# A change to a kernel

A Trainium2 kernel in Tile for eight cores. Each change is traced through the code before it is run; then its result is given, and at the end why.

## The inputs

From the reference program:

~~~python
D_MODEL = 1024
BATCH = 1
SEQ = 512
DEPTH = 1
CHUNK = 64
N_MEM = 256
EPS = 1e-6
NEG_INF = -1e30
N_NORMS = 6
BRANCH_DIM = D_MODEL // 2
N_BRANCH = 3
HEAD_DIM = 64
A_Q_HEADS = BRANCH_DIM // HEAD_DIM
A_KV_HEADS = 2
A_GROUP = A_Q_HEADS // A_KV_HEADS
A_Q_DIM = A_Q_HEADS * HEAD_DIM
A_KV_DIM = A_KV_HEADS * HEAD_DIM
WINDOW = 128
WINDOW_CHUNKS = WINDOW // CHUNK
ATT_BLOCK = 128
SGU_CHUNK = 128
SGU_GROUPS = 4
SGU_DIM = BRANCH_DIM
SGU_GROUP_DIM = SGU_DIM // SGU_GROUPS
POOL_WINDOWS = (2, 4, 8, 16)
POOL_GROUPS = 4
POOL_DIM = BRANCH_DIM
POOL_GROUP_DIM = POOL_DIM // POOL_GROUPS
IN_SIZES = (A_Q_DIM, A_KV_DIM, A_KV_DIM, SGU_DIM, SGU_DIM, POOL_DIM, N_BRANCH * D_MODEL)
IN_DIM = A_Q_DIM + 2 * A_KV_DIM + 2 * SGU_DIM + POOL_DIM + N_BRANCH * D_MODEL
MEM_HEADS = 4
MEM_HEAD_DIM = 128
MEM_DIM = MEM_HEADS * MEM_HEAD_DIM
D_FF = 4 * D_MODEL
kernel_name = "hybrid_gated_parallel_streaming_trunk"
_drawn_inputs = setup_float32
def setup_float32(seed: int = 0) -> dict:
    key = jax.random.key(0)
    ks = jax.random.split(key, 20)
    f32 = jnp.float32
    def dense(k, shape, fan_in):
        return jax.random.normal(k, shape, f32) * (fan_in ** -0.5)
    return {
        "x": jax.random.normal(ks[0], (BATCH, SEQ, D_MODEL), f32),
        "mem": jax.random.normal(ks[1], (BATCH, N_MEM, D_MODEL), f32),
        "g_norm": 1.0 + 0.1 * jax.random.normal(ks[2], (DEPTH, N_NORMS, D_MODEL), f32),
        "g_mem": 1.0 + 0.1 * jax.random.normal(ks[3], (DEPTH, D_MODEL), f32),
        "w_in": dense(ks[4], (DEPTH, D_MODEL, IN_DIM), D_MODEL),
        "attn_sinks": 0.5 * jax.random.normal(ks[5], (DEPTH, A_Q_HEADS), f32),
        "w_spatial": dense(ks[6], (DEPTH, SGU_GROUPS, SGU_CHUNK, SGU_CHUNK), SGU_CHUNK),
        "b_spatial": 1.0 + 0.1 * jax.random.normal(ks[7], (DEPTH, SGU_GROUPS, SGU_CHUNK), f32),
        "g_sgu": 1.0 + 0.1 * jax.random.normal(ks[8], (DEPTH, SGU_DIM), f32),
        "w_pool": dense(ks[9], (DEPTH, POOL_GROUPS, POOL_GROUP_DIM, POOL_GROUP_DIM), POOL_GROUP_DIM),
        "pool_scale": 1.0 + 0.1 * jax.random.normal(ks[10], (DEPTH, POOL_DIM), f32),
        "w_branch": dense(ks[11], (DEPTH, N_BRANCH, BRANCH_DIM, D_MODEL), BRANCH_DIM),
        "w_out": dense(ks[12], (DEPTH, D_MODEL, D_MODEL), D_MODEL),
        "w_q_mem": dense(ks[13], (DEPTH, D_MODEL, MEM_DIM), D_MODEL),
        "w_kv_mem": dense(ks[14], (DEPTH, D_MODEL, 2 * MEM_DIM), D_MODEL),
        "w_o_mem": dense(ks[15], (DEPTH, MEM_DIM, D_MODEL), MEM_DIM),
        "w_up": dense(ks[16], (DEPTH, D_MODEL, D_FF), D_MODEL),
        "w_down": dense(ks[17], (DEPTH, D_FF, D_MODEL), D_FF),
    }
def setup_float32(seed=0):
    import zlib
    import numpy as np
    out = dict(_drawn_inputs(seed))
    spreads = {}
    factors = {'attn_sinks': 23.983}
    for name, (base, spread) in spreads.items():
        noise = np.random.default_rng([zlib.crc32(name.encode()), seed]).standard_normal(out[name].shape)
        drawn = base * np.exp(spread * noise) if base else spread * noise
        out[name] = __import__('jax').numpy.asarray(drawn.astype(out[name].dtype))
    for name, factor in factors.items():
        out[name] = (out[name] * factor).astype(out[name].dtype)
    return out
def setup_inputs():
    return {k: jnp.asarray(v).astype(jnp.bfloat16) for k, v in setup_float32(0).items()}
~~~

## The kernel

This version passes the check below.

~~~python
import concourse.bass as bass
from concourse import mybir
A8 = ("core_a", "core_b", "hbm")
A4 = ("core_a", "core_b")
BF = mybir.dt.bfloat16
F32R = mybir.dt.float32r
F32 = mybir.dt.float32
ACT = mybir.ActivationFunctionType
OP = mybir.AluOpType
AX = mybir.AxisListType
ENG = mybir.EngineType
G = [list(range(8))]
EPS = 1e-6
NEG = -1e30
def input_shard_spec():
    return {
        "attn_sinks": (None, A8),
        "w_spatial": (None, A4, None, None),
        "b_spatial": (None, A4, None),
        "g_sgu": (None, A8),
        "w_branch": (None, None, None, A8),
        "w_out": (None, A8, None),
        "w_kv_mem": (None, None, A8),
        "w_up": (None, None, A8),
        "w_down": (None, A8, None),
    }
def kernel(tc, ins, outs):
    nc = tc.nc
    with tc.sbuf_pool(name="sb", bufs=1) as sb, tc.sbuf_pool(name="wk", bufs=2) as wk, \
            tc.psum_pool(name="ps", bufs=5) as ps, tc.psum_pool(name="pt", bufs=2) as pt, \
            tc.psum_pool(name="pw", bufs=1) as pwp:
        xch = dict(
            sstA=sb.tile([128, 8, 4], F32, name="sstA", tag="sstA"),
            ycA=sb.tile([128, 8, 256], BF, name="ycA", tag="ycA"),
            ybA=sb.tile([128, 8, 256], BF, name="ybA", tag="ybA"),
            yaA=sb.tile([128, 8, 256], BF, name="yaA", tag="yaA"),
            kvA=sb.tile([128, 8, 256], BF, name="kvA", tag="kvA"),
            hfA0=sb.tile([128, 8, 128], BF, name="hfA0", tag="hfA0"),
            hfA2=sb.tile([128, 8, 128], BF, name="hfA2", tag="hfA2"),
            hfA1=sb.tile([128, 8, 256], BF, name="hfA1", tag="hfA1"),
            eA0=sb.tile([128, 8, 256], BF, name="eA0", tag="eA0"),
            eA1=sb.tile([128, 8, 256], BF, name="eA1", tag="eA1"),
            dA0=sb.tile([128, 8, 256], BF, name="dA0", tag="dA0"),
            dA1=sb.tile([128, 8, 128], BF, name="dA1", tag="dA1"),
            dA2=sb.tile([128, 8, 128], BF, name="dA2", tag="dA2"),
            oA=sb.tile([128, 8, 512], BF, name="oA", tag="oA"),
        )
        names = list(xch)
        with tc.collective(replica_groups=G, shared_outs=[t[:] for t in xch.values()], sems=len(names)) as cc:
            def exch(nm, src, **kw):
                dst, sem = xch[nm][:], cc.sems[names.index(nm)]
                inc = cc.remote_dma_broadcast_einops(dst, src, remote_sem=sem, **kw)
                cc.wait_inc(sem, inc, acquire=[dst])
            with tc.manual_schedule(engines={ENG.PE, ENG.Activation, ENG.DVE, ENG.Pool, ENG.SP}):
                body(tc, nc, ins, ins["x"][0], outs[0], sb, wk, ps, pt, pwp, xch, exch)
AG = "R p f -> S p R f"
def body(tc, nc, ins, x, out, sb, wk, ps, pt, pwp, xch, exch):
    te, ve, se, ge, sp = nc.tensor, nc.vector, nc.scalar, nc.gpsimd, nc.sync
    def T(shape, dt, name, tag=None):
        return sb.tile(shape, dt, name=name, tag=tag or name)
    def W(shape, dt, name, tag, bufs=None):
        return wk.tile(shape, dt, name=name, tag=tag, **({"bufs": bufs} if bufs else {}))
    def P(name, dt=F32, cols=512):
        return ps.tile([128, cols], dt, name=name, tag="mm")
    def PT(name, dt=BF, cols=1024):
        return pt.tile([128, cols], dt, name=name, tag="tr")
    def after(dma, inst):
        tc.add_manual_dep(dma.ins, inst.ins.name,
                          mybir.DependencyInfo(mybir.DependencyClass.Sync, mybir.DependencyReason.DATA), reason="pace")
        return dma
    xt = T([128, 4, 1024], BF, "xt", "b1")
    gv_in = T([128, 128], BF, "gv_in")
    se.dma_start(out=gv_in[0:48, :], in_=ins["g_norm"][0].rearrange("j (k p) -> (j k) p", p=128))
    for i in range(4):
        sp.dma_start(out=xt[:, i, :], in_=x[i * 128:(i + 1) * 128, :])
    psc_in = T([4, 128], BF, "psc_in")
    se.dma_start(out=psc_in[:], in_=ins["pool_scale"][0].rearrange("(g p) -> g p", p=128))
    gmem = T([128, 8], BF, "gmem")
    pid = sp.partition_id()
    kvh = pid // 4
    win_v = ins["w_in"][0].rearrange("(k p) c -> p k c", p=128)
    wsv = T([128, 8, 64], BF, "wsv")
    wqk = T([128, 8, 128], BF, "wqk")
    wvc = T([128, 8, 128], BF, "wvc")
    wsu = T([128, 8, 64], BF, "wsu")
    wg = T([128, 8, 384], BF, "wg", "b3")
    def load_in(dst, col, n=64):
        return sp.dma_start(out=dst, in_=win_v[:, :, bass.ds(col, n)])
    load_in(wsv[:], pid * 64 + 1280)
    load_in(wqk[:, :, 0:64], pid * 64)
    load_in(wqk[:, :, 64:128], kvh * 64 + 512)
    load_in(wsu[:], pid * 64 + 768)
    load_in(wvc[:, :, 0:64], kvh * 64 + 640)
    load_in(wvc[:, :, 64:128], pid * 64 + 1792)
    for n in (0, 2):
        load_in(wg[:, :, n * 128:(n + 1) * 128], pid * 128 + (2304 + 1024 * n), 128)
    wpl = T([128, 4, 128], BF, "wpl")
    sp.dma_start(out=wpl[:], in_=ins["w_pool"][0].rearrange("g c d -> c g d"))
    wb = ins["w_branch"][0]
    wb2 = T([128, 4, 128], BF, "wb2")
    sp.dma_start(out=wb2[:], in_=wb[2].rearrange("(g c) d -> c g d", c=128))
    se.preload_act_table_set("exp_and_others")
    ident_f = T([128, 128], F32, "ident_f")
    ge.memset(ident_f[:], 0.0)
    ge.affine_select(out=ident_f[:], in_=ident_f[:], compare_op=OP.not_equal, fill=1.0, base=0,
                     pattern=[[-1, 128]], channel_multiplier=1)
    dts = T([128, 128], F32, "dts")
    ge.iota(dts[:], pattern=[[1, 128]], base=0, channel_multiplier=-1, allow_small_or_imprecise_dtypes=True)
    tp1 = T([128, 128], F32, "tp1")
    ge.iota(tp1[:], pattern=[[1, 128]], base=1, channel_multiplier=0, allow_small_or_imprecise_dtypes=True)
    sink = T([128, 1], BF, "sink")
    ge.dma_start(out=sink[:], in_=ins["attn_sinks"][0].partition_broadcast(128))
    mask = T([128, 2, 256], BF, "mask")
    ge.memset(mask[:], 0.0)
    ge.memset(mask[0:64, :, 192:256], NEG)
    ge.memset(mask[64:128, 1, 0:64], NEG)
    ge.memset(mask[:, 0, 0:128], NEG)
    gsgu = T([128, 64], BF, "gsgu")
    ge.dma_start(out=gsgu[:], in_=ins["g_sgu"][0].partition_broadcast(128))
    wsp = T([128, 128], BF, "wsp")
    ge.dma_start(out=wsp[:], in_=ins["w_spatial"][0, 0])
    bsp = T([1, 128], BF, "bsp")
    ge.dma_start(out=bsp[:], in_=ins["b_spatial"][0])
    ge.dma_start(out=gmem[:], in_=ins["g_mem"][0].rearrange("(p k) -> p k", k=8))
    wz = T([128, 512], BF, "wz")
    ve.memset(wz[:], 0.5)
    pwm = [pwp.tile([128, 512], F32, name="pwm", tag="pwm")]
    def warm(n, cols=512):
        for _ in range(n):
            te.matmul(pwm[0][:, 0:cols], wz[:, 0:128], wz[:, 0:cols], start=True, stop=True)
    warm(5)
    ones_f = T([128, 128], F32, "ones_f")
    ve.memset(ones_f[:], 1.0)
    nhalf = T([128, 4], F32, "nhalf")
    ve.memset(nhalf[:], -0.5)
    epst = T([128, 1], F32, "epst")
    ve.memset(epst[:], EPS)
    ones = T([1, 64], BF, "ones")
    ve.memset(ones[:], 1.0)
    wtab = T([128, 4, 2], F32, "wtab")
    for gi in range(4):
        ve.memset(wtab[:, gi, 0:1], float(2 << gi))
        ve.memset(wtab[:, gi, 1:2], 1.0 / (2 << gi))
    wsel = T([128, 2], F32, "wsel")
    ident = T([128, 128], BF, "ident")
    ve.tensor_copy(ident[:], ident_f[:])
    gcol = T([128, 52], F32, "gcol")
    rtp = T([128, 128], F32, "rtp")
    ve.reciprocal(rtp[:], tp1[:])
    ones_r = T([128, 128], F32R, "ones_r")
    ve.tensor_copy(ones_r[:], ones_f[:])
    pairm = T([128, 128], F32, "pairm")
    ve.tensor_copy(pairm[:, 0:64], ident_f[:, 64:128])
    ve.tensor_add(pairm[:, 0:64], pairm[:, 0:64], ident_f[:, 0:64])
    ve.tensor_copy(pairm[:, 64:128], pairm[:, 0:64])
    def gc(j):
        return gcol[:, j * 8:j * 8 + 8]
    hT = T([128, 8, 512], BF, "hT", "b2")
    msx = T([128, 4], F32, "msx")
    rs = T([128, 4], F32, "rs")
    dg = T([128, 4, 128], F32R, "dg")
    rsB = T([128, 512], F32, "rsB")
    def sq(i):
        junk = W([128, 1024], BF, f"jx{i}", "junk")
        se.activation(junk[:], xt[:, i, :], ACT.Square, scale=1.0 / 32, accum_out=msx[:, i:i + 1])
    def xT(i):
        tp = PT(f"tpx{i}")
        for k in range(8):
            te.transpose(tp[:, k * 128:(k + 1) * 128], xt[:, i, k * 128:(k + 1) * 128], ident[:])
        return tp
    def xT3():
        tp, tpb = PT("tpx3"), P("tpx3b", BF, 1024)
        for k in (5, 6, 7, 0, 1, 2, 3, 4):
            te.transpose((tp if k < 5 else tpb)[:, k * 128:(k + 1) * 128], xt[:, 3, k * 128:(k + 1) * 128], ident[:])
        return tp, tpb
    def xev(i, tp, lo, hi):
        ve.tensor_tensor(out=hT[:, lo:hi, i * 128:(i + 1) * 128],
                         in0=tp[:, lo * 128:hi * 128].rearrange("p (k t) -> p k t", k=hi - lo),
                         in1=gc(0)[:, lo:hi].unsqueeze(2).broadcast_to([128, hi - lo, 128]), op=OP.mult)
    def row_factor(i):
        s2 = slice(i, i + 2)
        ge.tensor_scalar(out=msx[:, s2], in0=msx[:, s2], scalar1=EPS, scalar2=None, op0=OP.add)
        ge.tensor_tensor(out=rs[:, s2], in0=msx[:, s2], in1=nhalf[:, s2], op=OP.pow)
    def diag(eng, i):
        eng.tensor_scalar(out=dg[:, i, :], in0=ident_f[:], scalar1=rs[:, i:i + 1], scalar2=None, op0=OP.mult)
    def rsrow(i):
        te.matmul(prs[i // 2][:, 0:256], ones_r[:], dg[:, i:i + 2, :].rearrange("p i t -> p (i t)"), start=True, stop=True)
    def sv(i):
        for k in range(8):
            te.matmul(psv[:, i * 64:i * 64 + 64], hT[:, k, i * 128:(i + 1) * 128], wsv[:, k, :], start=k == 0, stop=k == 7)
    for i in range(4):
        if i == 0:
            tpg = PT("tpg")
            te.transpose(tpg[:, 0:48], gv_in[0:48, :], ident[0:48, 0:48])
            ve.tensor_copy(gcol[:, 0:48], tpg[:, 0:48])
        tp = xT(i) if i < 3 else xT3()
        sq(i)
        if i < 3:
            xev(i, tp, 0, 8)
        else:
            xev(i, tp[0], 0, 5)
            for k in range(5, 8):
                se.activation(hT[:, k, 384:512], tp[1][:, k * 128:(k + 1) * 128], ACT.Copy, scale=gcol[:, k:k + 1])
        if i == 1:
            row_factor(0)
            diag(ge, 0)
            diag(ge, 1)
    row_factor(2)
    bandE = T([128, 128], BF, "bandE")
    bandD = T([128, 128], BF, "bandD")
    bandF = T([128, 128], BF, "bandF")
    tri = T([128, 128], F32, "tri")
    wm = T([128, 1], F32, "wm")
    tmpc = T([128, 128], F32, "tmpc")
    ge.tensor_copy(wsel[:], wtab[:, bass.ds(ge.partition_id() // 2, 1), :])
    ge.tensor_scalar(out=tri[:], in0=dts[:], scalar1=0.0, scalar2=None, op0=OP.is_ge)
    tmpd = T([128, 128], F32, "tmpd")
    ge.tensor_scalar(out=tmpd[:], in0=dts[:], scalar1=wsel[:, 0:1], scalar2=None, op0=OP.is_lt)
    ge.tensor_mul(tri[:], tri[:], tmpd[:])
    ge.tensor_scalar(out=wm[:], in0=wsel[:, 0:1], scalar1=-128.0, scalar2=None, op0=OP.add)
    ge.tensor_scalar(out=tmpd[:], in0=tri[:], scalar1=wsel[:, 1:2], scalar2=None, op0=OP.mult)
    ge.tensor_sub(bandD[:], tmpd[:], ident_f[:])
    ge.tensor_scalar(out=bandE[:], in0=dts[:], scalar1=wm[:], scalar2=wsel[:, 1:2], op0=OP.is_lt, op1=OP.mult)
    ge.tensor_scalar(out=tmpc[:], in0=rtp[:], scalar1=wsel[:, 1:2], scalar2=None, op0=OP.max)
    ge.tensor_mul(tmpc[:], tmpc[:], tri[:])
    ge.tensor_sub(bandF[:], tmpc[:], ident_f[:])
    psv = P("psv")
    prs = [P(f"prs{h}") for h in range(2)]
    pqk = [P(f"pqk{h}") for h in range(2)]
    def qk(h):
        for k in range(8):
            te.matmul(pqk[h][:, 0:256], wqk[:, k, :], hT[:, k, h * 256:h * 256 + 256], start=k == 0, stop=k == 7)
    sv(0)
    sv(1)
    qk(0)
    rsrow(0)
    qk(1)
    diag(ve, 2)
    diag(ve, 3)
    rsrow(2)
    qT = T([64, 512], BF, "qT")
    kT = T([64, 512], BF, "kT")
    svf = T([128, 4, 64], F32, "svf")
    sv2 = T([128, 256], F32, "sv2")
    svv = svf[:].rearrange("p t c -> p (t c)")
    GC, GA = 0.7978845608028654, 0.044715 ** 0.5
    gv = T([128, 4, 64], F32, "gv")
    gvv = gv[:].rearrange("p t c -> p (t c)")
    gsq = T([128, 4, 64], F32, "gsq")
    sst = T([128, 4], F32, "sst")
    rs8 = T([128, 4], F32, "rs8")
    se.copy(qT[:, 0:256], pqk[0][0:64, 0:256])
    se.copy(rsB[:, 0:256], prs[0][:, 0:256])
    ve.tensor_scalar(out=rs8[:], in0=rs[:], scalar1=0.125, scalar2=None, op0=OP.mult)
    ve.tensor_mul(kT[:, 0:256], pqk[0][64:128, 0:256], rsB[64:128, 0:256])
    se.copy(qT[:, 256:512], pqk[1][0:64, 0:256])
    se.copy(rsB[:, 256:512], prs[1][:, 0:256])
    ve.tensor_mul(kT[:, 256:512], pqk[1][64:128, 0:256], rsB[64:128, 256:512])
    pss = [P(f"pss{i}") for i in range(2)]
    def scores(n):
        o = pss[n // 2][:, (n % 2) * 256:(n % 2) * 256 + 256]
        te.matmul(o, ident[:], mask[:, 0 if n == 0 else 1, :], start=True, stop=False)
        q = qT[:, n * 128:(n + 1) * 128]
        if n == 0:
            te.matmul(o[:, 128:256], q, kT[:, 0:128], start=False, stop=True)
        else:
            te.matmul(o, q, kT[:, (n - 1) * 128:(n + 1) * 128], start=False, stop=True)
    scores(0)
    scores(1)
    sv(2)
    sv(3)
    scores(2)
    scores(3)
    def sgu_gelu():
        ve.scalar_tensor_tensor(out=sv2[:], in0=sv2[:], scalar=1.0, in1=svv, op0=OP.add, op1=OP.mult)
        se.activation(sv2[:], sv2[:], ACT.Tanh, scale=GC)
    pvc = P("pvc")
    for tt in range(4):
        for k in range(8):
            te.matmul(pvc[:, tt * 128:(tt + 1) * 128], hT[:, k, tt * 128:(tt + 1) * 128], wvc[:, k, :], start=k == 0, stop=k == 7)
    nsink = T([128, 1], F32, "nsink")
    ve.tensor_scalar(out=nsink[:], in0=sink[:], scalar1=-1.0, scalar2=None, op0=OP.mult)
    sinkf = T([128, 1], F32, "sinkf")
    ve.tensor_copy(sinkf[:], sink[:])
    mx = T([128, 4], F32, "mx")
    negm = T([128, 4], F32, "negm")
    pa = T([128, 4, 256], BF, "pa")
    sm = T([128, 4], F32, "sm")
    es = T([128, 4], F32, "es")
    rden = T([128, 4], F32, "rden")
    def softmax_max(i):
        s2 = slice(2 * i, 2 * i + 2)
        ve.tensor_reduce(out=mx[:, s2], in_=pss[i][:].rearrange("p (n k) -> p n k", n=2), axis=AX.X, op=OP.max)
        ve.tensor_mul(mx[:, s2], mx[:, s2], rs8[:, s2])
        ve.tensor_scalar(out=negm[:, s2], in0=mx[:, s2], scalar1=-1.0, scalar2=nsink[:], op0=OP.mult, op1=OP.min)
    def softmax_exp(i):
        s2 = slice(2 * i, 2 * i + 2)
        for n in (2 * i, 2 * i + 1):
            se.activation(pa[:, n, :], pss[i][:, (n % 2) * 256:(n % 2) * 256 + 256], ACT.Exp,
                          scale=rs8[:, n:n + 1], bias=negm[:, n:n + 1], accum_out=sm[:, n:n + 1])
        se.activation(es[:, s2], negm[:, s2], ACT.Exp, bias=sinkf[:])
    gsh = T([128, 64], BF, "gsh")
    gvg = T([128, 4, 64], F32, "gvg")
    vc = T([128, 4, 128], BF, "vc")
    suf = T([128, 256], F32, "suf")
    su2 = T([128, 256], F32, "su2")
    uT2 = T([128, 256], F32, "uT2")
    paT = T([128, 4, 2, 128], BF, "paT")
    paTf = paT[:].rearrange("p n k q -> p (n k q)")
    tpa = [PT(f"tpa{i}") for i in range(2)]
    pv_ = P("pv")
    ya = T([128, 256], BF, "ya")
    def vc_evac(i):
        ve.tensor_tensor(out=vc[:, i:i + 2, :], in0=pvc[:, i * 128:(i + 2) * 128].rearrange("p (t c) -> p t c", t=2),
                         in1=rs[:, i:i + 2].unsqueeze(2).broadcast_to([128, 2, 128]), op=OP.mult)
    def softmax_scale(i):
        s2 = slice(2 * i, 2 * i + 2)
        ve.tensor_add(sm[:, s2], sm[:, s2], es[:, s2])
        ve.reciprocal(rden[:, s2], sm[:, s2])
        for n in (2 * i, 2 * i + 1):
            ve.tensor_scalar(out=pa[:, n, :], in0=pa[:, n, :], scalar1=rden[:, n:n + 1], scalar2=None, op0=OP.mult)
    def paT_mm(i):
        for n in (2 * i, 2 * i + 1):
            for kh in range(2):
                if n == 0 and kh == 0:
                    continue
                j = (n % 2) * 2 + kh
                te.transpose(tpa[i][:, j * 128:(j + 1) * 128], pa[:, n, kh * 128:(kh + 1) * 128], ident[:])
    def paT_evac(i):
        lo = 128 if i == 0 else 0
        return ve.tensor_copy(paTf[:, i * 512 + lo:i * 512 + 512], tpa[i][:, lo:512])
    def pvm(i):
        for n in (2 * i, 2 * i + 1):
            o = pv_[64 * i:64 * i + 64, (n % 2) * 128:(n % 2) * 128 + 128]
            if n:
                te.matmul(o, vc[:, n - 1, 0:64], paT[:, n, 0, :], start=True, stop=False)
            te.matmul(o, vc[:, n, 0:64], paT[:, n, 1, :], start=n == 0, stop=True)
    gth = T([128, 3, 512], F32, "gth")
    gate = T([128, 3, 512], BF, "gate")
    pgs = {}
    def gate_mm(n, lo=0, hi=8):
        if n not in pgs:
            pgs[n] = P(f"pg{n}")
        for k in range(lo, hi):
            te.matmul(pgs[n][:], wg[:, k, n * 128:(n + 1) * 128], hT[:, k, :], start=k == 0, stop=k == 7)
    def gate_act(n):
        ve.tensor_mul(gth[:, n, :], pgs[n][:], rsB[:])
        se.activation(gate[:, n, :], gth[:, n, :], ACT.Tanh, scale=0.5)
    wspT = T([128, 128], BF, "wspT")
    rsg = T([128, 4], F32, "rsg")
    rsg2 = T([128, 4], F32, "rsg2")
    vn = T([128, 4, 64], BF, "vn")
    def warm_gate(lo, hi):
        if 0 not in pgs:
            pgs[0] = pwp.tile([128, 512], F32, name="pg0", tag="pwm")
        gate_mm(0, lo, hi)
    def pool_mm():
        for n in range(4):
            o = pp[64 * (n // 2):64 * (n // 2) + 64, (n % 2) * 128:(n % 2) * 128 + 128]
            te.matmul(o, vc[:, n, 64:128], (bandF if n == 0 else bandD)[:], start=True, stop=n == 0)
            if n:
                te.matmul(o, vc[:, n - 1, 64:128], bandE[:], start=False, stop=True)
    wbd = T([128, 2, 8, 128], BF, "wbd")
    load_in(wg[:, :, 128:256], pid * 128 + (2304 + 1024), 128)
    sp.dma_start(out=wbd[0:64], in_=wb[0:2].rearrange("b (r c) d -> c b r d", c=64))
    mt_ = T([128, 2, 1024], BF, "mt")
    sp.dma_start(out=mt_[:], in_=ins["mem"][0].rearrange("(i p) c -> p i c", p=128))
    wkv = T([128, 8, 128], BF, "wkv")
    sp.dma_start(out=wkv[:], in_=ins["w_kv_mem"][0].rearrange("(p k) c -> p k c", k=8))
    softmax_max(0)
    softmax_exp(0)
    ve.tensor_tensor(out=svf[:], in0=psv[:, 0:256].rearrange("p (t c) -> p t c", t=4),
                     in1=rs[:].unsqueeze(2).broadcast_to([128, 4, 64]), op=OP.mult)
    se.activation(sv2[:], svv, ACT.Square, scale=GA)
    softmax_max(1)
    softmax_exp(1)
    sgu_gelu()
    softmax_scale(0)
    warm_gate(0, 2)
    paT_mm(0)
    vc_evac(0)
    ve.scalar_tensor_tensor(out=gvv, in0=sv2[:], scalar=1.0, in1=svv, op0=OP.add, op1=OP.mult)
    se.activation(gsq[:], gv[:], ACT.Square)
    ge.tensor_scalar(out=gsh[:], in0=gsgu[:], scalar1=0.5, scalar2=None, op0=OP.mult)
    ge.tensor_mul(gvg[:], gv[:], gsh[:].unsqueeze(1).broadcast_to([128, 4, 64]))
    paT_evac(0)
    for tt in (2, 3):
        se.activation(vc[:, tt, :], pvc[:, tt * 128:(tt + 1) * 128], ACT.Copy, scale=rs[:, tt:tt + 1])
    softmax_scale(1)
    sst_ev = ve.tensor_reduce(out=sst[:], in_=gsq[:], axis=AX.X, op=OP.add)
    exch("sstA", sst[:], repeat=AG)
    sstA = xch["sstA"]
    ge.tensor_copy(wbd[64:128], wbd[0:64])
    psu = P("psu")
    for k in range(8):
        for th in range(2):
            te.matmul(psu[64 * th:64 * th + 64, 0:256], wsu[:, k, :], hT[:, k, th * 256:th * 256 + 256],
                      start=k == 0, stop=k == 7)
    warm_gate(2, 4)
    pvm(0)
    paT_mm(1)
    tps = PT("tps")
    te.transpose(tps[:, 0:128], wsp[:], ident[:])
    te.transpose(tps[:, 128:132], psc_in[:], ident[0:4, 0:4])
    for th in range(2):
        hp = slice(64 * th, 64 * th + 64)
        if th == 1:
            paT_evac(1)
        ve.tensor_mul(suf[hp, :], psu[hp, 0:256], rsB[hp, th * 256:th * 256 + 256])
    se.activation(su2[:], suf[:], ACT.Square, scale=GA)
    pp = P("pp")
    pool_mm()
    warm_gate(4, 6)
    pvm(1)
    yc = T([128, 256], BF, "yc")
    se.copy(yc[:], pp[:, 0:256])
    ya_ev = se.copy(ya[:], pv_[:, 0:256])
    exch("yaA", ya[:], repeat=AG)
    yaA = xch["yaA"]
    exch("ycA", yc[:], repeat=AG)
    ycA = xch["ycA"]
    ve.tensor_copy(wspT[:], tps[:, 0:128])
    ve.tensor_copy(gcol[:, 48:52], tps[:, 128:132])
    ve.memset(wspT[64:128, 0:64], 0.0)
    ve.scalar_tensor_tensor(out=su2[:], in0=su2[:], scalar=1.0, in1=suf[:], op0=OP.add, op1=OP.mult)
    se.activation(su2[:], su2[:], ACT.Tanh, scale=GC)
    ve.tensor_reduce(out=rsg[:], in_=sstA[:].rearrange("p r f -> p f r"), axis=AX.X, op=OP.add)
    ve.tensor_scalar(out=rsg[:], in0=rsg[:], scalar1=0.25 / 512, scalar2=EPS, op0=OP.mult, op1=OP.add)
    ge.tensor_tensor(out=rsg2[:], in0=rsg[:], in1=nhalf[:], op=OP.pow)
    ge.tensor_mul(wb2[:], wb2[:], gcol[:, 48:52].unsqueeze(2).broadcast_to([128, 4, 128]))
    warm_gate(6, 8)
    gate_act(0)
    pwm[0] = pwp.tile([128, 512], F32, name="pwm2", tag="pwm")
    wos = T([128, 1024], BF, "wos")
    after(sp.dma_start(out=wos[:], in_=ins["w_out"][0]), ya_ev)
    xr = T([128, 512], BF, "xr")
    for h in range(2):
        sp.dma_start(out=xr[64 * h:64 * h + 64, :], in_=x[bass.ds(pid * 64, 64), h * 512:(h + 1) * 512])
    gb = [T([128, 512], BF, f"gb{j}") for j in range(3)]
    def load_gb(j):
        for h in range(2):
            sp.dma_start(out=gb[j][64 * h:64 * h + 64, :],
                         in_=ins["g_norm"][0, 2 * j + 1, h * 512:(h + 1) * 512].partition_broadcast(64))
    load_gb(0)
    tpw = PT("tpw")
    for g in range(4):
        te.transpose(tpw[:, g * 128:(g + 1) * 128], wpl[:, g, :], ident[:])
    gate_mm(2)
    wplT = T([128, 4, 2, 2, 64], BF, "wplT")
    for cp in range(2):
        se.copy(wplT[:, :, :, cp, :], tpw[:, 0:512].rearrange("p (g r c) -> p g r c", g=4, r=2))
    ve.tensor_mul(vn[:], gvg[:], rsg2[:].unsqueeze(2).broadcast_to([128, 4, 64]))
    ve.scalar_tensor_tensor(out=uT2[:], in0=su2[:], scalar=1.0, in1=suf[:], op0=OP.add, op1=OP.mult)
    gate_act(2)
    psp = P("psp")
    for th in range(2):
        o = psp[64 * th:64 * th + 64, 0:256]
        te.matmul(o.rearrange("p (n j) -> p n j", n=2), ones[:], bsp[:].unsqueeze(1).broadcast_to([1, 2, 128]), start=True, stop=False)
        for n in range(2):
            te.matmul(o[:, n * 128:n * 128 + 128], vn[:, 2 * th + n, :], wspT[:], start=False, stop=n == 1)
    yb = T([128, 256], BF, "yb")
    yb_ev = ve.scalar_tensor_tensor(out=yb[:], in0=psp[:, 0:256], scalar=0.5, in1=uT2[:], op0=OP.mult, op1=OP.mult)
    exch("ybA", yb[:], repeat=AG)
    ybA = xch["ybA"]
    wq = T([128, 8, 512], BF, "wq", "b1")
    wq_ld = sp.dma_start(out=wq[:], in_=ins["w_q_mem"][0].rearrange("(k p) c -> p k c", p=128))
    wom = T([128, 4, 1024], BF, "wom")
    after(wq_ld, yb_ev)
    sp.dma_start(out=wom[:], in_=ins["w_o_mem"][0].rearrange("(k p) c -> p k c", p=128))
    load_gb(1)
    mg = [T([128, 512], BF, f"mg{i}") for i in range(3)]
    mgb = T([128, 4, 8, 16], BF, "mgb")
    def branch(b, yA, w, last=False):
        pb = [P(f"pb{b}{th}") for th in range(2)]
        for R in range(8):
            for th in range(2):
                hp = slice(64 * th, 64 * th + 64)
                te.matmul(pb[th][:, 0:256], w[hp, R, :], yA[hp, R, :], start=R == 0, stop=R == 7)
        for th in range(2):
            sl = slice(th * 256, th * 256 + 256)
            ve.scalar_tensor_tensor(out=mg[b][:, sl], in0=gate[:, b, sl], scalar=1.0, in1=pb[th][:, 0:256],
                                    op0=OP.add, op1=OP.mult)
            if last:
                ve.tensor_tensor(out=mgb[:, :, 4 * th:4 * th + 4].rearrange("p q s j -> p s q j"),
                                 in0=mg[b][:, sl].rearrange("p (s q j) -> p s q j", s=4, q=4),
                                 in1=mg[2][:, sl].rearrange("p (s q j) -> p s q j", s=4, q=4), op=OP.add)
    branch(0, yaA, wbd[:, 0])
    wpb = T([128, 8, 128], BF, "wpb")
    for hf in range(2):
        pw = P(f"pw{hf}")
        for q in range(4):
            R = hf * 4 + q
            te.matmul(pw[:, q * 128:(q + 1) * 128], wplT[:, R // 2, R % 2, :, :].rearrange("p a c -> p (a c)"),
                      wb2[:, R // 2, :], start=True, stop=True)
        se.copy(wpb[:, hf * 4:hf * 4 + 4, :].rearrange("p r d -> p (r d)"), pw[:])
    gate_mm(1)
    gate_act(1)
    branch(2, ycA, wpb)
    ve.tensor_add(mg[2][:], mg[0][:], mg[2][:])
    se.preload_act_table_set("natural_log_exp_and_others")
    branch(1, ybA, wbd[:, 1], last=True)
    def partial_out(nm, terms, dst, scale, widths):
        dn = T([128, 8 * 512], BF, f"dn{nm}", "b3")
        c0 = 0
        for c, wd in enumerate(widths):
            d = dn[:, 8 * c0:8 * (c0 + wd)].rearrange("p (h q f) -> p h q f", h=2, q=4)
            for q0 in (0, 2):
                pds = [P(f"pd{nm}{c}{q}") for q in (q0, q0 + 1)]
                for m, (l, w) in enumerate(terms):
                    for q, pd in zip((q0, q0 + 1), pds):
                        for h in range(2):
                            te.matmul(pd[:, h * wd:h * wd + wd], l(q), w[:, h * 512 + c0:h * 512 + c0 + wd],
                                      start=m == 0 and h == 0, stop=m == len(terms) - 1 and h == 1)
                src = [pd[:, 0:2 * wd].rearrange("p (h f) -> p h f", h=2) for pd in pds]
                ve.tensor_scalar(out=d[:, :, q0, :], in0=src[0], scalar1=scale, scalar2=None, op0=OP.mult)
                se.activation(d[:, :, q0 + 1, :], src[1], ACT.Copy, scale=scale)
            exch(f"{dst}{c}", d.rearrange("p h q f -> p (h q) f"), rearrange="R (S j) q f -> S (q j) R f")
            c0 += wd
    def sum_parts(nm, dst, widths):
        pz = P(nm)
        c0 = 0
        for c, wd in enumerate(widths):
            for R in range(8):
                te.matmul(pz[:, c0:c0 + wd], ident[:], xch[f"{dst}{c}"][:, R, :], start=R == 0, stop=R == 7)
            c0 += wd
        return pz
    partial_out("y", [(lambda q: mgb[:, q].rearrange("p s j -> p (s j)"), wos)], "eA", 0.5, (256, 256))
    def exp_ln(r, src, bias):
        se.activation(r, src, ACT.Ln, scale=1.0 / 1024, bias=bias)
        se.activation(r, r, ACT.Exp, scale=-0.5)
    def sums(nm, cols, n):
        pr = P(f"pr{nm}")
        te.matmul(pr[:, 0:n], pairm[:], cols, start=True, stop=True)
        return pr
    def square_sum(nm, src, acc):
        junk = W([128, 512], BF, f"j{nm}", "junk5")
        se.activation(junk[:], src, ACT.Square, accum_out=acc)
    xs_ = T([128, 1], F32, "xs_")
    xx = T([128, 1], F32, "xx")
    square_sum("xr", xr[:], xs_[:])
    pxx = sums("xx", xs_[:], 1)
    ve.tensor_copy(xx[:], pxx[:, 0:1])
    msm = T([128, 2], F32, "msm")
    rsm = T([128, 2], F32, "rsm")
    mT = T([128, 8, 256], BF, "mT")
    dgm = T([128, 2, 128], F32R, "dgm")
    for i in range(2):
        tp = PT(f"tpm{i}")
        mv = mt_[:, i, :].rearrange("t (p k) -> t k p", k=8)
        for k in range(8):
            te.transpose(tp[:, k * 128:(k + 1) * 128], mv[:, k, :], ident[:])
        ve.tensor_tensor(out=mT[:, :, i * 128:(i + 1) * 128], in0=tp[:].rearrange("p (k t) -> p k t", k=8),
                         in1=gmem[:].unsqueeze(2).broadcast_to([128, 8, 128]), op=OP.mult)
        junk = W([128, 1024], BF, f"jm{i}", "junk")
        se.activation(junk[:], mt_[:, i, :], ACT.Square, scale=1.0 / 32, accum_out=msm[:, i:i + 1])
    ge.tensor_scalar(out=msm[:], in0=msm[:], scalar1=EPS, scalar2=None, op0=OP.add)
    ge.tensor_tensor(out=rsm[:], in0=msm[:], in1=nhalf[:, 0:2], op=OP.pow)
    y1 = sum_parts("y1", "eA", (256, 256))
    def rowproj(nm, lhs, w, nk):
        o = P(nm)
        for k in range(nk):
            for h in range(2):
                te.matmul(o[64 * h:64 * h + 64, :], lhs[:, k, :], w[:, k, h * 512:(h + 1) * 512],
                          start=k == 0, stop=k == nk - 1)
        return o
    def residual_norm(nm, y, g, xin, xx, xo, gj, dst, each=None, fill=0, mid=None, mid2=None):
        s = T([128, 3], F32, f"s{nm}")
        r = T([128, 2], F32, f"r{nm}")
        w = T([128, 4], F32, f"w{nm}")
        u = W([128, 512], F32, f"u{nm}", "rt")
        ju = W([128, 512], F32, f"ju{nm}", "ju")
        square_sum(f"{nm}0", y, s[:, 0:1])
        ve.tensor_scalar(out=w[:, 0:1], in0=xx, scalar1=1.0 / 1024, scalar2=EPS, op0=OP.mult, op1=OP.add)
        ve.tensor_scalar(out=w[:, 1:2], in0=xx, scalar1=-1.0, scalar2=None, op0=OP.mult)
        ve.tensor_mul(u[:], y, g[:])
        warm(2)
        p0 = sums(f"{nm}0", s[:, 0:1], 1)
        if mid:
            mid()
        else:
            warm(3)
        square_sum(f"{nm}1", u[:], s[:, 1:2])
        ve.scalar_tensor_tensor(out=ju[:], in0=u[:], scalar=2.0, in1=xin[:], op0=OP.mult, op1=OP.mult, accum_out=s[:, 2:3])
        exp_ln(r[:, 0:1], p0[:, 0:1], epst[:])
        if mid2:
            se.copy(rsmB[:], pkv[:, 256:512])
        p1 = sums(f"{nm}1", s[:, 1:3], 2)
        warm(fill)
        tot = T([128, 2], F32, f"tot{nm}")
        ve.tensor_copy(tot[:], p1[:, 0:2])
        ve.scalar_tensor_tensor(out=w[:, 2:3], in0=tot[:, 0:1], scalar=r[:, 0:1], in1=tot[:, 1:2], op0=OP.mult, op1=OP.add)
        ve.scalar_tensor_tensor(out=w[:, 2:3], in0=w[:, 2:3], scalar=r[:, 0:1], in1=w[:, 1:2], op0=OP.mult, op1=OP.max)
        exp_ln(r[:, 1:2], w[:, 2:3], w[:, 0:1])
        if mid2:
            mid2()
        ve.scalar_tensor_tensor(out=xo[:], in0=u[:], scalar=r[:, 0:1], in1=xin[:], op0=OP.mult, op1=OP.add)
        hb = W([128, 512], BF, f"hb{nm}", "hb")
        ve.tensor_scalar(out=hb[:], in0=xo[:], scalar1=r[:, 1:2], scalar2=None, op0=OP.mult)
        tp = PT(f"tp{nm}")
        for j in range(4):
            te.transpose(tp[:, j * 128:(j + 1) * 128], hb[:, j * 128:(j + 1) * 128], ident[:])
        for h in range(2):
            ve.tensor_tensor(out=dst[:, 4 * h:4 * h + 4, :],
                             in0=tp[:, 0:512].rearrange("p (j h t) -> p h j t", j=4, h=2)[:, h],
                             in1=gc(gj)[:, 4 * h:4 * h + 4].unsqueeze(2).broadcast_to([128, 4, 64]), op=OP.mult)
            if each:
                each(h)
        ve.tensor_sub(w[:, 3:4], w[:, 2:3], w[:, 1:2])
        return w[:, 3:4]
    x1 = T([128, 512], F32, "x1")
    hmT = T([128, 8, 64], BF, "hmT")
    pkv = P("pkv")
    rsmB = T([128, 256], F32, "rsmB")
    kv = T([128, 256], BF, "kv")
    def kv_mm():
        for k in range(8):
            te.matmul(pkv[:, 0:256], wkv[:, k, :], mT[:, k, :], start=k == 0, stop=k == 7)
        for i in range(2):
            ge.tensor_scalar(out=dgm[:, i, :], in0=ident_f[:], scalar1=rsm[:, i:i + 1], scalar2=None, op0=OP.mult)
        te.matmul(pkv[:, 256:512], ones_r[:], dgm[:].rearrange("p i t -> p (i t)"), start=True, stop=True)
    def kv_out():
        nonlocal_ev.append(ve.tensor_mul(kv[:], pkv[:, 0:256], rsmB[:]))
    nonlocal_ev = []
    xx1 = residual_norm("a", y1[:], gb[0], xr, xx[:], x1, 2, hmT, fill=5, mid=kv_mm, mid2=kv_out)
    exch("kvA", kv[:], repeat=AG)
    kvA = xch["kvA"]
    wup = T([128, 8, 512], BF, "wup")
    wup_ld = sp.dma_start(out=wup[:], in_=ins["w_up"][0].rearrange("(k p) c -> p k c", p=128))
    after(wup_ld, nonlocal_ev[0])
    wdn = T([128, 4, 1024], BF, "wdn", "b2")
    sp.dma_start(out=wdn[:], in_=ins["w_down"][0].rearrange("(k p) c -> p k c", p=128))
    load_gb(2)
    pq = P("pq")
    for h in range(4):
        for k in range(8):
            te.matmul(pq[:, h * 64:(h + 1) * 64], wq[:, k, h * 128:(h + 1) * 128], hmT[:, k, :], start=k == 0, stop=k == 7)
    qm = T([128, 4, 64], BF, "qm")
    ve.tensor_copy(qm[:].rearrange("p h t -> p (h t)"), pq[:, 0:256])
    tpv = PT("tpv")
    for h in range(4):
        for m in range(2):
            j = h * 2 + m
            te.transpose(tpv[:, j * 128:(j + 1) * 128], kvA[:, 4 + h, m * 128:(m + 1) * 128], ident[:])
    vm = T([128, 4, 2, 128], BF, "vm")
    se.copy(vm[:].rearrange("p h m d -> p (h m d)"), tpv[:])
    pms = P("pms")
    for h in range(4):
        a, b = h // 2, h % 2
        te.matmul(pms[64 * a:64 * a + 64, b * 256:(b + 1) * 256], qm[:, h, :], kvA[:, h, :], start=True, stop=True)
    warm(5)
    mm = T([128, 2], F32, "mm_")
    sc = 128.0 ** -0.5
    ve.tensor_reduce(out=mm[:], in_=pms[:].rearrange("p (b m) -> p b m", b=2), axis=AX.X, op=OP.max)
    ve.tensor_scalar(out=mm[:], in0=mm[:], scalar1=-sc, scalar2=None, op0=OP.mult)
    pm = T([128, 2, 256], BF, "pm")
    sms = T([128, 2], F32, "sms")
    rds = T([128, 2], F32, "rds")
    for b in range(2):
        se.activation(pm[:, b, :], pms[:, b * 256:(b + 1) * 256], ACT.Exp, scale=sc, bias=mm[:, b:b + 1], accum_out=sms[:, b:b + 1])
    ve.reciprocal(rds[:], sms[:])
    for b in range(2):
        ve.tensor_scalar(out=pm[:, b, :], in0=pm[:, b, :], scalar1=rds[:, b:b + 1], scalar2=None, op0=OP.mult)
    tpm = PT("tpm")
    for b in range(2):
        for m in range(2):
            j = b * 2 + m
            te.transpose(tpm[:, j * 128:(j + 1) * 128], pm[:, b, m * 128:(m + 1) * 128], ident[:])
    pmT = T([128, 2, 2, 2, 64], BF, "pmT")
    ve.tensor_copy(pmT[:].rearrange("p b m a t -> p (b m a t)"), tpm[:, 0:512])
    po = P("po")
    for h in range(4):
        a, b = h // 2, h % 2
        for m in range(2):
            te.matmul(po[:, h * 64:(h + 1) * 64], vm[:, h, m, :], pmT[:, b, m, a, :], start=m == 0, stop=m == 1)
    oT = T([128, 4, 64], BF, "oT")
    ve.tensor_copy(oT[:].rearrange("p h t -> p (h t)"), po[:, 0:256])
    warm(1)
    ym = rowproj("ym", oT, wom, 4)
    x2 = T([128, 512], F32, "x2")
    hfm = T([128, 8, 64], BF, "hfm")
    HF = {0: (0, 2), 2: (2, 4), 1: (4, 8)}
    def hf_send(h):
        for p in ((0, 2), (1,))[h]:
            lo, hi = HF[p]
            exch(f"hfA{p}", hfm[:, lo:hi, :].rearrange("p k t -> p (k t)"), repeat=AG)
    residual_norm("c", ym[:], gb[1], x1, xx1, x2, 4, hfm,
                  hf_send, fill=5)
    warm(6)
    ht = T([128, 4, 4, 8, 16], BF, "ht")
    pu = [P(f"pu{m}") for m in range(4)]
    def up(m, p):
        lo, hi = HF[p]
        hfA = xch[f"hfA{p}"][:].rearrange("p r (k t) -> p r k t", k=hi - lo)
        for k in range(lo, hi):
            te.matmul(pu[m][:].rearrange("p (r t) -> p r t", r=8), wup[:, k, m * 128:(m + 1) * 128], hfA[:, :, k - lo, :],
                      start=k == 0, stop=k == 7)
    for p in (0, 2):
        for m in range(4):
            up(m, p)
    for m in range(4):
        up(m, 1)
        rl = W([128, 512], BF, f"rl{m}", "rl")
        se.activation(rl[:], pu[m][:], ACT.Relu)
        ve.tensor_mul(ht[:, m].rearrange("p q s j -> p s q j"), rl[:].rearrange("p (s q j) -> p s q j", s=8, q=4),
                      rl[:].rearrange("p (s q j) -> p s q j", s=8, q=4))
    partial_out("f", [(lambda q, m=m: ht[:, m, q].rearrange("p s j -> p (s j)"), wdn[:, m]) for m in range(4)], "dA", 1.0, (256, 128, 128))
    pz = sum_parts("pz", "dA", (256, 128, 128))
    xo = T([128, 512], BF, "xo")
    se_ = T([128, 1], F32, "se_")
    re = T([128, 1], F32, "re")
    ue = W([128, 512], F32, "ue", "rt")
    square_sum("e", pz[:], se_[:])
    ve.tensor_mul(ue[:], pz[:], gb[2][:])
    pe_ = sums("e", se_[:], 1)
    exp_ln(re[:], pe_[:, 0:1], epst[:])
    ve.scalar_tensor_tensor(out=xo[:], in0=ue[:], scalar=re[:], in1=x2[:], op0=OP.mult, op1=OP.add)
    exch("oA", xo[:], repeat=AG)
    oA = xch["oA"]
    ov = out[0].rearrange("(r t) (h f) -> h t r f", r=8, h=2)
    for h in range(2):
        (sp, se)[h].dma_start(out=ov[h], in_=oA[64 * h:64 * h + 64, :, :])
~~~

## The check

Each version is built for the chip and then run in the instruction-level simulator with its race detector on. The run must end, and the outputs must be finite and agree with the reference within bounds. A version can fail by a data race, a semaphore race, a deadlock, NaN or inf, wrong values, a read of memory that it has not written, or a refusal by the build. The simulator fills memory that was never written with NaN and refuses most reads of bytes that still belong to an earlier tile. Tile gives a tile its slot at its first write; tiles of one tag take their slots in the order in which the code first writes them, while other ready work may be reordered; a deadlock over slots is found when the kernel is built.

## Change 1, to the kernel above

~~~diff
--- before.py
+++ after.py
@@ -1,5 +1,11 @@
 import concourse.bass as bass
 from concourse import mybir
+from concourse.replica_groups import (
+    TRN2_NUM_CORES_PER_NODE as NODE,
+    PhysicalAddress,
+    get_dma_mask_from_physical,
+    logical_to_physical_core_id,
+)
 A8 = ("core_a", "core_b", "hbm")
 A4 = ("core_a", "core_b")
 BF = mybir.dt.bfloat16
@@ -51,10 +57,23 @@
                 dst, sem = xch[nm][:], cc.sems[names.index(nm)]
                 inc = cc.remote_dma_broadcast_einops(dst, src, remote_sem=sem, **kw)
                 cc.wait_inc(sem, inc, acquire=[dst])
+            def to_rank0(nm, src, then):
+                sem = cc.sems[names.index(nm)]
+                for arm in tc.SwitchCoreId([ENG.Pool, ENG.SP, ENG.Activation]):
+                    rank = arm.logical % 8
+                    phys = [logical_to_physical_core_id(arm.logical % NODE - rank + r, arm.node_id_4, trn_type="TRN2")
+                            for r in range(8)]
+                    masks = [get_dma_mask_from_physical(p, phys[0]) for p in phys]
+                    to = PhysicalAddress.from_phys(phys[0])
+                    cc.remote_dma(xch[nm][:, rank, :], src, remote_sem=sem, pid=to.pnc, routing_id=to.rid,
+                                  dma_engine_mask=masks[rank])
+                    if rank == 0:
+                        cc.wait_inc(sem, sum(bin(m).count("1") for m in masks), acquire=[xch[nm][:]])
+                        then()
             with tc.manual_schedule(engines={ENG.PE, ENG.Activation, ENG.DVE, ENG.Pool, ENG.SP}):
-                body(tc, nc, ins, ins["x"][0], outs[0], sb, wk, ps, pt, pwp, xch, exch)
+                body(tc, nc, ins, ins["x"][0], outs[0], sb, wk, ps, pt, pwp, xch, exch, to_rank0)
 AG = "R p f -> S p R f"
-def body(tc, nc, ins, x, out, sb, wk, ps, pt, pwp, xch, exch):
+def body(tc, nc, ins, x, out, sb, wk, ps, pt, pwp, xch, exch, to_rank0):
     te, ve, se, ge, sp = nc.tensor, nc.vector, nc.scalar, nc.gpsimd, nc.sync
     def T(shape, dt, name, tag=None):
         return sb.tile(shape, dt, name=name, tag=tag or name)
@@ -714,8 +733,9 @@
     pe_ = sums("e", se_[:], 1)
     exp_ln(re[:], pe_[:, 0:1], epst[:])
     ve.scalar_tensor_tensor(out=xo[:], in0=ue[:], scalar=re[:], in1=x2[:], op0=OP.mult, op1=OP.add)
-    exch("oA", xo[:], repeat=AG)
     oA = xch["oA"]
     ov = out[0].rearrange("(r t) (h f) -> h t r f", r=8, h=2)
-    for h in range(2):
-        (sp, se)[h].dma_start(out=ov[h], in_=oA[64 * h:64 * h + 64, :, :])
+    def store():
+        for h in range(2):
+            (sp, se)[h].dma_start(out=ov[h], in_=oA[64 * h:64 * h + 64, :, :])
+    to_rank0("oA", xo[:], store)
~~~

### Trace

1. The diff, hunk by hunk.
 - Hunk 1 imports `NODE`, `PhysicalAddress`, `get_dma_mask_from_physical` and `logical_to_physical_core_id`.
 - Hunk 2 adds `to_rank0`: the semaphore of `nm`, a core switch on Pool, SP and Activation, one `cc.remote_dma` per arm into `xch[nm][:, rank, :]`, and on rank 0 one `wait_inc` followed by `then()`.
 - Hunk 3 passes `to_rank0` to `body`.
 - Hunk 4 replaces the all-gather of `xo` into `oA` with `to_rank0("oA", xo[:], store)`. The two stores to `out` move into `store`. No pool tag, PSUM bank or tile size changes.

2. New names. `to_rank0` is defined inside the `with tc.collective` block, where `cc`, `names` and `xch` exist, and it is called through `body`. `store` closes over `ov`, `oA`, `sp` and `se`, all bound before the call. The earlier loop name `h` in `store` is local. One shadowing question: is `sp` or `se` rebound in `body`? `se_` and `re` are other names, and `sp` is bound once by `te, ve, se, ge, sp = ...`. The names resolve.

3. Core numbers. For `arm.logical` 0, `rank` is 0 and the list is 0 + r for r in 0..7, so logical 0..7. For `arm.logical` 3, `rank` is 3 and the base is 3 - 3 = 0, giving 0..7 again. For 7 the base is 7 - 7 = 0. For 11 the rank is 3 and the base is 8, so 8..15. Thus `phys[0]` is the same core for all eight members of an aligned group, and `phys[rank]` is the sender itself. `G = [list(range(8))]` is such a group. The targets agree across arms.

4. Shapes and placement. `xo` is [128, 512] BF. `xch["oA"]` is [128, 8, 512], so `xch[nm][:, rank, :]` is [128, 512] with 1024 bytes per partition at byte offset rank * 1024. Rank 0 writes bytes 0..1023, rank 3 writes 3072..4095, rank 7 writes 7168..8191. These are disjoint and fill the 8192 bytes. The former `AG = "R p f -> S p R f"` put source R at `[p, R, f]`, the same place. Partition is dim 0 on both sides and the last dim is contiguous; no dtype cast occurs. The store reads `oA[64 * h:64 * h + 64, :, :]` into `h t r f`: every byte it reads on rank 0 has one writer.

5. Semaphore count. The suspicion is that the wait on rank 0 differs from what the eight sends deliver. Each sender r uses `dma_engine_mask=masks[rank]`, with `masks[r] = get_dma_mask_from_physical(phys[r], phys[0])`. Rank 0 waits for the sum of the set bits of all eight masks, built from the same `p, phys[0]` pairs. The Trainium skill on DMA says that each participating engine's last descriptor is a strongly ordered +1 which lands after that engine's data. If every masked engine posts one, the sum is exactly the full count: eight masks of k bits give 8k. A lower sum cannot be met by part of one sender plus another, since the target equals the total. The self send of rank 0 is included, with its own mask, on both sides. The body of `remote_dma` is not printed, so its increment per engine is not shown; the lines are consistent with one another.

6. Could the semaphore be shared? `cc.sems[names.index(nm)]` selects the one for `oA`, and `sems=len(names)` gives one per name. `exch("oA", ...)` was its only other user and is removed. The old wait for `oA` left with it: on ranks 1..7 nothing increments that semaphore any more and nothing waits on it there. No wait is stranded.

7. Order of the data before the send. `xo` is written by the DVE `scalar_tensor_tensor`. `src` is read by the remote DMA in each arm, so the dependency is an ordinary tile read after write, tracked by the tile framework. `xo` has its own tag and no later writer, so an outstanding send on ranks 1..7 cannot be overwritten in the printed code.

8. Order of the arrival before the store. On rank 0, `wait_inc(..., acquire=[xch[nm][:]])` covers all of `oA`, and `then()` follows in the same arm. The stores are on SP and Activation, and both engines are in the switch list beside Pool. The acquire names the tile which both stores read. This closes the order for each of them. All earlier exchanges use the same `acquire` form, and here too it covers eight different senders under one total, which step 5 found complete.

9. Is the destination ready when another core sends? `oA` has tag `oA` in a one-buffer pool, is listed in `shared_outs`, and has no earlier user in the body. A fast rank can send when rank 0 is still finishing; it writes bytes that nothing on rank 0 reads before the wait. By this point every rank has also consumed data from rank 0 (`dA0..2`), so rank 0 has entered the collective.

10. Deadlock. Ranks 1..7 issue a send, and their arm holds no `wait_inc`. Rank 0 issues its own send before its wait. No wait of a sender depends on rank 0's store. PE and DVE are outside the switch and have no work after `xo`. Pool, SP and Activation reach the switch at the end of their streams; the last Activation work before it, `exp_ln` for `re`, feeds `xo` and comes earlier in code. No cycle appears.

11. Early exit of ranks 1..7. Before the change each rank waited for all data of `oA`. Now rank 5 may end while rank 0 still waits. All data inbound to rank 5 is consumed earlier: its `pz` needs every `dA` part, and `xo` needs `pz`. Its outbound parts land under waits at the receivers. How the collective's end treats a pending send is not printed.

12. The output itself. `store()` now runs only where `rank == 0`. On ranks 1..7 `outs[0]` is never written. If the check reads each core's copy, those copies are unwritten and NaN would be read. If it reads the group's first core only, the result is complete. The printed check says "the outputs" without saying whose, and `input_shard_spec` covers inputs only. This is the one open question, and no printed line makes a reader of the other copies.

13. Crossbar hazard. The Trainium skill's page on debugging hangs warns of crossbar transposes in flight with remote writes. The kernel transposes on TensorE and no DMA transpose is issued, so neither cycle can form.

14. Weighing. Addressing, slots, the wait total and the store order agree. The riskiest new access is rank 0's read of `oA`, closed by `cc.wait_inc(sem, sum(...), acquire=[xch[nm][:]])`. The remaining doubts are the unwritten `out` on ranks 1..7, which would show as NaN, and the unprinted increment per masked engine. The forecast is a pass, with moderate confidence.

Verdict before the run: it passes the check (chance of passing: 64 in 100).

### Result

The version passed the check.

## Why change 1 passed

A near version read memory that it had not written, or went out of bounds:

~~~text
concourse.bass_interp.WorkerFailure: Worker process crashed during simulation: 2 (exit code 1), 3 (exit code 1), 5 (exit code 1), 6 (exit code 1), 7 (exit code 1), 8 (exit code 1)
Worker 2 raised RuntimeError: Attempt to read data for sbuf tensor oA_122 (id: 19) accessed memory that's uninitialized
(The other workers' errors are in this exception's `raised`, and on stderr.)
~~~

From that version to this one:

~~~diff
--- before.py
+++ after.py
@@ -58,7 +58,7 @@
                 inc = cc.remote_dma_broadcast_einops(dst, src, remote_sem=sem, **kw)
                 cc.wait_inc(sem, inc, acquire=[dst])
-            def to_rank0(nm, src):
+            def to_rank0(nm, src, then):
                 sem = cc.sems[names.index(nm)]
-                for arm in tc.SwitchCoreId([ENG.Pool]):
+                for arm in tc.SwitchCoreId([ENG.Pool, ENG.SP, ENG.Activation]):
                     rank = arm.logical % 8
                     phys = [logical_to_physical_core_id(arm.logical % NODE - rank + r, arm.node_id_4, trn_type="TRN2")
@@ -70,4 +70,5 @@
                     if rank == 0:
                         cc.wait_inc(sem, sum(bin(m).count("1") for m in masks), acquire=[xch[nm][:]])
+                        then()
             with tc.manual_schedule(engines={ENG.PE, ENG.Activation, ENG.DVE, ENG.Pool, ENG.SP}):
                 body(tc, nc, ins, ins["x"][0], outs[0], sb, wk, ps, pt, pwp, xch, exch, to_rank0)
@@ -733,7 +734,8 @@
     exp_ln(re[:], pe_[:, 0:1], epst[:])
     ve.scalar_tensor_tensor(out=xo[:], in0=ue[:], scalar=re[:], in1=x2[:], op0=OP.mult, op1=OP.add)
-    to_rank0("oA", xo[:])
     oA = xch["oA"]
     ov = out[0].rearrange("(r t) (h f) -> h t r f", r=8, h=2)
-    for h in range(2):
-        (sp, se)[h].dma_start(out=ov[h], in_=oA[64 * h:64 * h + 64, :, :])
+    def store():
+        for h in range(2):
+            (sp, se)[h].dma_start(out=ov[h], in_=oA[64 * h:64 * h + 64, :, :])
+    to_rank0("oA", xo[:], store)
~~~

The risk is the read of `oA` by a core that receives nothing. Every arm sends to `phys[0]`, so on ranks 1 to 7 no byte of `oA` is ever written. The rule, from the code and the tools' settled facts: as called here, `cc.wait_inc` executes nothing; it makes this core's later reads and writes of the `acquire` buffer wait for the count, and the join pads the other arms up to the largest. A store after the join is therefore released on every rank, though data landed only on rank 0.

The near version did that: its `(sp, se)[h].dma_start(...)` stood after `to_rank0("oA", xo[:])`, and the message names `oA_122` as uninitialized on worker 2, likely a rank other than 0. Here `then()` stands under `if rank == 0:`, and the switch list adds `ENG.SP` and `ENG.Activation`, the engines that issue the stores. So only the filled copy is read, after the arm's count, the sum of the same masks that the eight senders use. Their slices `xch[nm][:, rank, :]` are eight blocks of 1024 bytes and fill the 8192 bytes per partition.

On a chip. No chip run of this version is shown, and a pass in the simulator leaves that open.

The trace in hindsight. The forecast was right. Steps 4, 8 and 12 decide it together: eight slices fill rank 0's `oA`, the storing engines are in the switch, and `store()` runs "only where `rank == 0`". No step says outright that the peers' `oA` stays unwritten, which is the near version's fault.

Step 6 is false in "nothing increments that semaphore any more": the join pads ranks 1 to 7 up to rank 0's total. Its "nothing waits on it there" fails too, since the end of the kernel, which comes after the join, waits for that total. Step 10 is false in "before its wait": `wait_inc` executes no wait there; the two stores wait for the count, and so does the end of the kernel. Step 1 counts four hunks, but the diff has three: the second both adds `to_rank0` and passes it to `body`.

Step 5 rested on a guess about one increment per masked engine; the pass supports it. Steps 11 and 12 left doors open: the simulator run ended cleanly, and the unwritten `out` on ranks 1 to 7 did not fail the check.

To carry over. When an all-gather becomes a send to one core, check that each read of the destination sits in the arm of the core that receives, with its issuing engines in the switch; a count satisfied after the join does not mean that bytes arrived.
